# A change to a kernel

A Trainium2 kernel in raw Bass. Each change is traced through the code before it is run; then its result is given, and at the end why.

## The inputs

From the reference program:

~~~python
D_MODEL = 1024
BATCH = 1
SEQ = 512
DEPTH = 2
N_MEM = 256
BLOCK_Q = 128
MIX_WIDTH = D_MODEL
MEM_WIDTH = D_MODEL // 4
MAIN_WIDTH = MIX_WIDTH - MEM_WIDTH
MEM_HEADS = 4
MEM_DIM = MEM_WIDTH // MEM_HEADS
MLA_V = 64
MLA_HEADS = MAIN_WIDTH // MLA_V
MLA_NOPE = 64
MLA_ROPE = 32
MLA_QK = MLA_NOPE + MLA_ROPE
Q_LORA = 384
KV_LORA = 256
ROPE_THETA = 10000.0
MAX_POS_OFFSET = 4096
FOX_DIM = 64
FOX_HEADS = MAIN_WIDTH // FOX_DIM
EPS = 1e-6
N_A = (DEPTH + 1) // 2
N_B = DEPTH // 2
A_IN = Q_LORA + KV_LORA + MLA_ROPE + MEM_WIDTH + MIX_WIDTH
B_IN = 3 * MAIN_WIDTH + FOX_HEADS + MEM_WIDTH + MIX_WIDTH
CHUNK = 64
HGRN_BLOCK = 16
SB_BLOCK = 128
N_EVEN = (DEPTH + 1) // 2
N_ODD = DEPTH // 2
A_HEADS = 4
A_DK = 128
A_DV = 128
A_QK = A_HEADS * A_DK
A_V = A_HEADS * A_DV
B_HEADS = 4
B_HD = 128
B_WIDTH = B_HEADS * B_HD
P_EVEN = 2 * A_QK + 2 * A_V + 3 * B_WIDTH
MIX_EVEN = A_V + B_WIDTH
C_HEADS = 8
C_DQK = 64
C_DV = 128
C_QK = C_HEADS * C_DQK
C_V = C_HEADS * C_DV
def setup_inputs(seed=0):
    out = dict(first_inputs(seed))
    for name, value in second_inputs(seed + 1).items():
        if name != "x":
            out[name + "_2"] = value
    return out
def setup_inputs(seed=0):
    import zlib
    import numpy as np
    out = dict(_drawn_inputs(seed))
    spreads = {}
    factors = {'norm_pre': 2.839,
     'norm_post': 4.898,
     'mem_norm': 8.0,
     'q_norm_a': 6.825,
     'kv_norm_a': 4.431,
     'ada_b_2': 2.892,
     'norm_mix_g_2': 8.0,
     'norm_ffn_g_2': 8.0,
     'hgrn_norm_g_2': 8.0,
     'odd_conv_b_2': 64.0,
     'odd_norm_g_2': 64.0,
     'ffn_conv_b_2': 21.402,
     'final_g_2': 8.195,
     'odd_conv_w_2': 5.505}
    for name, (base, spread) in spreads.items():
        noise = np.random.default_rng([zlib.crc32(name.encode()), seed]).standard_normal(out[name].shape)
        drawn = base * np.exp(spread * noise) if base else spread * noise
        out[name] = jnp.asarray(drawn.astype(out[name].dtype))
    for name, factor in factors.items():
        out[name] = (out[name] * factor).astype(out[name].dtype)
    return out
~~~

## The kernel

This version passes the check below. Parts that the changes do not touch are left out, as marked.

~~~python
from contextlib import ExitStack
import numpy as np
import concourse.bass as bass
from concourse import mybir
P = 128
S = 512
NB = S // P
D = 1024
KT = D // P
M = 256
DEPTH = 2
EPS = 1e-6
HEADS = 12
MEM_HEADS = 4
Q_LORA, KV_LORA, ROPE, NOPE = 384, 256, 32, 64
MLA_SCALE = float(NOPE + ROPE) ** -0.5
HD = 64
MAIN = HEADS * HD
# ... lines 19 to 23 left out
GROUP = 32
RING = 3
SPLIT = 2
CHUNK = 256
# ... lines 28 to 38 left out
WIDE = [S - P * j for j in range(NB)]
OFF = [0, 512, 896, 1152]
# ... lines 41 to 62 left out
C_ID, C_ONE, C_NINCL, C_NONE, C_CAUSAL, C_ROT, C_FREQ = 0, 128, 256, 384, 512, 640, 768
C_COLS = 769
HG_LEVELS = [1, 2, 4, 8, 16, 32, 64]
def constants():
# ... lines 67 to 79 left out
    c[:, C_FREQ] = np.tile(freq, 2 * P // ROPE)
# ... lines 81 to 85 left out
    before = np.where(t <= s, -1e30, 0.0).astype(np.float32)
    return np.concatenate([c, m.reshape(P, -1), before], axis=1)
def weight_plan(a):
# ... lines 89 to 91 left out
    plan = []
    ada = [("ada", c[1], KT, CHUNK) for l in range(DEPTH) for c in k8("ada", a["ada_w_2"][l], 0, 6 * D)]
    def add(chunks, behind=()):
        for n, c in enumerate(chunks):
            plan.append(c)
            for _ in range(behind[n] if n < len(behind) else 0):
                plan.append(ada.pop(0))
    for l in range(DEPTH):
        add(k8("mem.v", a["w_mem_kv"][l], M, 2 * M))
    for l in reversed(range(DEPTH)):
        add(k8("mem.k", a["w_mem_kv"][l], 0, M))
    w = a["w_in_a"][0]
    add(k8("in_a.cq", w, 0, 256) + k8("in_a.cq", w, 256, 512) + k8("in_a.kr", w, 512, 672)
# ... lines 105 to 114 stand in the diff
    add(gates[:1] + k8("in_b.f", w, 3 * MAIN, 3 * MAIN + P))
    add(k8("in_b.v", w, 2 * MAIN, 3 * MAIN) + k8("in_b.qm", w, 2316, 2572) + gates[1:] + k8("in_b.q", w, 0, MAIN)
        + k8("in_b.k", w, MAIN, 2 * MAIN), 13 * (1,))
    add(k8("out_b", a["w_out"][1], 0, D), (0, 1, 1, 1))
    w = a["even_w_in_2"][0]
    for name, lo, behind in (("qa", 0, (0, 1)), ("fa", 512, (1, 1)), ("ia", 1024, (1, 1)), ("qb", 2048, ()), ("kb", 2560, ()),
                          ("vb", 3072, ()), ("ga", 1536, (1, 1))):
        add(k8("even." + name, w, lo, lo + 512), behind)
# ... lines 123 to 160 left out
        self.eng, self.seen = eng, {}
    def wait_ge(self, sem, value):
        if self.seen.get(sem.name, 0) < value:
            self.eng.wait_ge(sem, value)
            self.seen[sem.name] = value
class Chain:
    def __init__(self, eng, sem):
        self.eng, self.sem, self.n = eng, sem, 0
    def step(self, ins):
        ins.then_inc(self.sem, 1)
# ... lines 171 to 176 left out
def two_block_kernel(nc, a, out):
    plan = weight_plan(a)
# ... lines 179 to 181 left out
    with ExitStack() as ctx:
# ... lines 183 to 189 left out
        ring = sb("ring", [P, RING, KT * CHUNK])
# ... lines 191 to 211 left out
        wh = sb("wh", [P, SPLIT, KT * CHUNK], F32R)
        wl = sb("wl", [P, SPLIT, KT * CHUNK], F32R)
# ... lines 214 to 223 left out
        ropes = slice(NOPE, NOPE + ROPE)
        rot4 = consts[:, C_ROT:C_ROT + P]
        rot = rot4[ropes, ropes]
# ... lines 227 to 235 left out
        xa = pair("xa", 0, 16, KT, S)
# ... lines 237 to 239 left out
        cq, ckv = at("cq", 48, 3, S), at("ckv", 54, 2, S)
        cqs, ckvs, kr = pair("cqs", 80, 86, 3, S), pair("ckvs", 92, 96, 2, S), at("kr", 100, S)
        rt, qr = at("rt", 48, 4, S), at("qr", 106, HEADS * ROPE // P, S)
        qf, kf = at("qf", 0, HEADS, S), at("kf", 24, HEADS, S)
        v1 = at("v1", 48, NB, MAIN)
        gate = at("gate", 60, KT, S)
# ... lines 246 to 292 left out
        landed = [sem(f"chunk_landed{n}") for n in range(RING)]
        filled = sem("banks_filled")
        emptied = {"act": sem("emptied_by_act"), "dve": sem("emptied_by_dve"),
# ... lines 296 to 298 left out
        wh_ready, wl_ready, w_part = sem("weights_high_part"), sem("weights_low_part"), sem("chunk_part_used")
# ... lines 300 to 327 left out
        post_scaled, mem_normed, cq_normed = sem("post_scaled"), sem("mem_normed"), sem("cq_normed")
# ... lines 329 to 331 left out
        tiles, index, chunks, rotation = [], {}, [], []
        released, tile_chunk, mark = [], [], {}
        def wait_emptied(eng, key):
            _, owner, nth, _ = tiles[index[key]]
            eng.wait_ge(emptied[owner], nth + 1)
# ... lines 337 to 347 left out
        def _(eng):
# ... lines 349 to 351 left out
            def free(n):
                _, who, nth, _ = tiles[n]
                if who in emptied:
                    pe.wait_ge(emptied[who], nth + 1)
                else:
                    pe.wait_ge(*who)
            def bank(key, owner):
                if len(rotation) >= ROT:
                    free(rotation[-ROT])
                rotation.append(len(tiles))
                return opened(key, owner, banks[(len(rotation) - 1) % ROT])
# ... lines 363 to 369 left out
            def warm(count, aside=False, n=S):
                if not count:
                    return
                if aside:
                    pe.wait_ge(ssq_taken, counts["hn"])
                elif len(rotation) >= ROT:
                    free(rotation[-ROT])
                b = ssq_bank if aside else banks[len(rotation) % ROT]
                for _ in range(count):
                    eng.matmul(b[:, 0:n], ident, consts[:, 0:n], start=True, stop=True)
# ... lines 380 to 392 left out
            def done(ins):
                ins.then_inc(filled, 1)
            def chunk(stage):
                n = len(chunks)
                name, _, kt, cols = plan[n]
                assert name == stage, (name, stage)
                chunks.append("pe")
                while len(chunks) < len(plan) and plan[len(chunks)][0] == "ada":
                    chunks.append("ada")
                    counts["ada"] += 1
                m = len(released)
                released.append(None)
                pe.wait_ge(wl_ready, m + 1)
                return m, [v[:, m % SPLIT, 0:kt * cols].rearrange("p (t n) -> p t n", t=kt) for v in (wh, wl)]
            def chunk_done(m, part=None):
                released[m] = (filled, len(tiles)) if part is None else (w_part, part)
            def ada_sums(lag):
                while counts["sum"] < counts["ada"] - lag:
                    j = counts["sum"]
                    pe.wait_ge(ada_done, j + 1)
                    taken = sum(j >= n for n in ADA_UNTIL)
                    if taken:
                        pe.wait_ge(mod_ready, taken)
                    for half in range(2):
                        mm = eng.matmul(mod_bank[:, 2 * j + half:2 * j + half + 1],
                                        acc[:, j % ACC, half * P:(half + 1) * P], ones[:, 0:1], start=True, stop=True)
                    mm.then_inc(ada_summed, 1)
                    counts["sum"] += 1
# ... lines 421 to 426 left out
            def features(key, owner, ws, cols, xs, kts, ready, n=S):
                b = bank(key, owner)
                for k in range(kts):
                    pe.wait_ge(xl_ready, SPLIT_AT[ready] + k + 1)
                    mm = three(b[0:cols.stop - cols.start, 0:n], ws, cols, xs, k, slice(0, n), k == 0, k == kts - 1)
                done(mm)
            def tokens(key, owner, ws, cols, xs, kts, blk, ready):
                b = bank(key, owner)
                pe.wait_ge(xl_ready, SPLIT_AT[ready] + kts)
                for k in range(kts):
                    mm = three(b[:, 0:cols.stop - cols.start], ws, cols, xs, k, slice(blk * P, (blk + 1) * P),
                               k == 0, k == kts - 1, swap=True)
                done(mm)
# ... lines 440 to 444 left out
            def norm_spread(last_use, groups=NB):
                k = counts["spread"]
                b = bank(("rs", k), last_use)
                pe.wait_ge(rstd_ready, k + 1)
                rows = groups * GROUP
                for g in range(groups):
                    pick = ident[0:rows, g * GROUP:g * GROUP + 1].to_broadcast([rows, P])
                    mm = eng.matmul(b[:, g * P:(g + 1) * P], pick, var[0:rows, k % 2, :], start=(g == 0), stop=(g == groups - 1),
                                    skip_group_check=True)
                done(mm)
                counts["spread"] += 1
            def ssq(t, total):
                i = counts["sq"]
                pe.wait_ge(sq_ready, i + 1)
                if t == 0:
                    pe.wait_ge(ssq_taken, counts["hn"])
                    counts["hn"] += 1
                group_sums(sq[:, i % 2, :], range(NB), t == 0, t == total - 1).then_inc(sq_used, 1)
                counts["sq"] += 1
# ... lines 464 to 472 left out
            def wide(keys, owner, ws, xs, kts, ready, n=S, behind=None):
                bs = [bank(key, owner) for key in keys]
                for k in range(kts):
                    pe.wait_ge(xl_ready, SPLIT_AT[ready] + k + 1)
                    for t, b in enumerate(bs):
                        mm = three(b[:, 0:n], ws, slice(t * P, (t + 1) * P), xs, k, slice(0, n), k == 0, k == kts - 1)
                        if k == kts - 1:
                            done(mm)
                    if behind is not None:
                        behind(k)
            def project(stage, nchunks, owner, ready, xs, tok=False, lag=None, fill=0, t=0):
                warm(fill)
                for _ in range(nchunks):
                    m, ws = chunk(stage)
                    cols = ws[0].shape[2]
                    if tok:
                        for b in range(NB):
                            tokens((stage, t, b), owner, ws, slice(0, cols), xs, KT, b, ready)
                        t += 1
                    elif cols == CHUNK:
                        wide([(stage, t), (stage, t + 1)], owner, ws, xs, KT, ready)
                        t += 2
                    else:
                        features((stage, t), owner, ws, slice(0, cols), xs, KT, ready)
                    chunk_done(m)
                    if lag is not None:
                        ada_sums(lag)
# ... lines 500 to 555 left out
            for b in range(2):
                done(joint(bank(("ktok", b), "act"), (both(kwh), both(kwl)), b, range(KT)))
                if b == 0:
                    norm_spread((scaled, KT))
            def turn_keys():
                for l in range(DEPTH):
                    kb_ = bank(("kT", l), "act")
# ... lines 563 to 568 left out
                    done(t)
            for c in range(2):
                m, ws = chunk("in_a.cq")
                wide([("cq", 2 * c + t) for t in range(2)], "act", ws, xa, KT, "x_a")
                chunk_done(m)
                if c == 0:
                    turn_keys()
                ada_sums(1)
            m, ws = chunk("in_a.kr")
            features(("cq", 4), "act", ws, slice(0, P), xa, KT, "x_a")
            features(("kr",), "act", ws, slice(P - NOPE, P + ROPE), xa, KT, "x_a")
# ... lines 580 to 599 stand in the diff
                m, ws = chunk("q_nope")
# ... lines 601 to 621 stand in the diff
                        wait_emptied(pe, (("in_a.qm", "in_b.qm")[l], 1))
                        wait_emptied(pe, ("kT", DEPTH - 1))
                    for g, blocks in enumerate(BLOCKS):
                        b = bank(("s", l, h, g), "act")
                        for i in blocks:
                            kd, n, at_col = (NOPE + ROPE, HD + 2)[l], keys(h, i), column(h, i)
                            first, last = i == blocks[0], i == blocks[-1]
                            if h < HEADS:
                                eng.matmul(b[:, at_col:at_col + n], qf[0:kd, h, i * P:n], kf[0:kd, h, 0:n],
# ... lines 631 to 633 left out
                            else:
                                g_ = h - HEADS
                                rows = slice(HD * (g_ % 2), HD * (g_ % 2) + HD)
# ... lines 637 to 639 left out
                        done(mm)
                def transposes(h):
                    par = h % 2
                    for g, blocks in enumerate(BLOCKS):
                        b = bank(("t", l, h, g), "dve" if g == 2 else "act")
# ... lines 645 to 651 left out
                                to = column(h, i) + j * P
                                t = eng.transpose(b[:, to:to + P], probs[:, par, src:src + P], ident)
                        done(t)
                def apply(pair, part):
                    heads = (2 * pair, 2 * pair + 1)
                    if part == 0:
                        if pair:
# ... lines 659 to 664 stand in the diff
                    else:
                        opened(("o", l, pair), "dve", ssq_bank)
                    nk = NB if heads[0] < HEADS else 2
                    for j in applied(pair, part):
                        first = j * P if heads[0] < HEADS else 0
                        for h in heads:
                            o = ssq_bank[HD * (h % 2):HD * (h % 2) + HD, first:S]
                            at_col = j * turned(h) + first
                            if h < HEADS:
                                v = v1[:, j, h * HD:(h + 1) * HD]
                            else:
                                v = vm[:, l, j, (h - HEADS) * HD:(h - HEADS + 1) * HD]
                            mm = eng.matmul(o, v, probsT[:, h % TURNED, at_col:at_col + S - first], start=(j == 0),
                                            stop=(j == nk - 1))
                    if part:
                        done(mm)
                stage, ready = ("out_a", "out_b")[l], ("y_a", "y_b")[l]
                places = {}
                def outputs(c, m, ws, ts, ks):
                    for k in ks:
                        pe.wait_ge(xl_ready, SPLIT_AT[ready] + k + 1)
                        for t in ts:
# ... lines 687 to 689 left out
                                       k == KT - 1)
                            if k == KT - 1:
                                opened_at(places[c, t], (stage, 2 * c + t), "act")
                                tile_chunk[-1] = m
                                done(mm)
                for h in range(16):
                    scores(h)
# ... lines 697 to 703 stand in the diff
                first = chunk(stage)
                outputs(0, *first, range(2), range(5))
                transposes(15)
                outputs(0, *first, range(2), range(5, 7))
                apply(7, 0)
                apply(7, 1)
                second = chunk(stage)
                outputs(1, *second, range(1), range(6))
                outputs(0, *first, range(2), range(7, KT))
                chunk_done(first[0])
                ada_sums(1)
                outputs(1, *second, range(1), range(6, KT))
                outputs(1, *second, range(1, 2), range(KT))
                chunk_done(second[0])
                ada_sums(1)
# ... lines 719 to 726 stand in the diff
                for c in range(2, 4):
                    m, ws = chunk(stage)
                    if c < 3:
                        wide([(stage, 2 * c + t) for t in range(2)], "act", ws, ys, KT, ready)
                    else:
                        for t in range(2):
                            features((stage, 2 * c + t), "act", ws, slice(t * P, (t + 1) * P), ys, KT, ready)
                    chunk_done(m)
                    ada_sums(1)
                ssq_summed()
                warm(2)
                norm_spread((post_scaled, KT * (l + 1)))
                warm(1)
                if l == 0:
                    return
                for t in range(KT):
                    ssq(t, KT)
                    warm(int(t < KT - 1), n=S // 2)
                warm(2)
                norm_spread((scaled, KT * (l + 1)))
                warm(3)
            out_first(0)
            m, ws = chunk("in_b.gate")
            wide([("in_b.gate", t) for t in range(2)], "dve", ws, xb, KT, "x_b", behind=lambda k: ssq(k, KT))
            chunk_done(m)
            m, ws = chunk("in_b.f")
            features(("f",), "dve", ws, slice(0, P), xb, KT, "x_b")
            chunk_done(m)
            k = counts["spread"]
            norm_spread("act")
            b = bank(("token_rs",), "act")
            done(eng.matmul(b[:, 0:NB], var[:, k % 2, :], ident.rearrange("p (g r) -> p g r", r=GROUP)[:, :, 0],
                            start=True, stop=True))
            ada_sums(1)
            project("in_b.v", 3, "act", "x_b", xb, tok=True, lag=1)
            project("in_b.qm", 1, "dve", "x_b", xb, lag=1)
# ... lines 763 to 769 stand in the diff
            attention(1)
            out_first(1)
            ada_sums(0)
            for name in ("qa", "fa"):
                project("even." + name, 2, "act", "x_even", xe, lag=1)
            project("even.ia", 2, "act", "x_even", xe, tok=True, lag=1)
            ada_sums(0)
            def level(name, lhs, rhs):
                for h in range(HG_HEADS):
                    b = bank(name + (h,), "dve")
# ... lines 780 to 783 left out
                    done(mm)
# ... lines 785 to 790 left out
            def outer(n):
                pe.wait_ge(hx_ready, n + 1)
                for h in range(HG_HEADS):
                    b = bank(("lv", n, h), "dve")
# ... lines 795 to 1055 left out
        def take(eng, key, owner):
            n = index[key]
            assert tiles[n][1] == owner
            eng.wait_ge(filled, n + 1)
            return tiles[n][3]
# ... lines 1061 to 1064 left out
        def transposed(eng, who, l, h, owner):
            for g in (0, 1) if owner == "act" else (2,):
# ... lines 1067 to 1069 left out
                for i in BLOCKS[g]:
# ... lines 1071 to 1074 left out
                    dst = rows.rearrange("p (j n) -> p j n", j=nk)[:, :, skip * P:(skip + 1) * P]
                    ins = eng.activation(dst, src, ACT.Copy) if owner == "act" else eng.tensor_copy(dst, src)
                ins.then_inc(emptied[owner], 1)
        @block.sync
        def _(eng):
# ... lines 1080 to 1083 left out
            for n, (name, src, kt, cols) in enumerate(plan):
                if n == DEPTH:
                    eng.dma_start(x_tok[:], a["x"][0].rearrange("(b p) d -> p b d", p=P)).then_inc(loaded_x, 16)
                if n >= RING:
                    user = chunks[n - RING]
                    sp.wait_ge({"pe": wl_ready, "ada": ada_done, "mem": mem_low}[user], chunks[:n - RING + 1].count(user))
                dst = ring[:, n % RING, 0:kt * cols].rearrange("p (t n) -> p t n", t=kt)
                if len(src.shape) == 4:
                    for t in range(kt):
                        eng.dma_start(dst[:, t, :].rearrange("p (h n) -> p h n", h=src.shape[2]), src[:, t]
                                      ).then_inc(landed[n % RING], 16)
                    continue
                eng.dma_start(dst, src).then_inc(landed[n % RING], 16)
# ... lines 1097 to 1103 left out
        def _(eng):
# ... lines 1105 to 1108 left out
            pe_at = [n for n, c in enumerate(plan) if c[0] not in ("ada", "mem.v", "mem.k")]
            load_vectors(eng, 0)
            eng.dma_start(bf[0:HEADS, 0:1], a["b_f"].rearrange("a h -> h a")).then_inc(loaded_p, 16)
            eng.dma_start(bf[0:16, 1:2], a["odd_gate_b_2"].rearrange("a h -> h a")).then_inc(loaded_p, 16)
            eng.dma_start(pos_i[:, :], a["positions"][0].partition_broadcast(P)).then_inc(loaded_p, 16)
            def split_weights(upto):
                while used["w"] < min(upto, len(released)):
                    m = used["w"]
                    n = pe_at[m]
                    act.wait_ge(*(released[m - SPLIT] if m >= SPLIT else (filled, mark["mem.v"])))
                    act.wait_ge(landed[n % RING], landing[n])
                    w = plan[n][2] * plan[n][3]
                    h = w // 2 if m in halved else 0
                    eng.activation(wh[:, m % SPLIT, h:w], ring[:, n % RING, h:w], ACT.Copy).then_inc(wh_ready, 1)
                    used["w"] += 1
            def split_half(m):
                n = pe_at[m]
                act.wait_ge(*released[m - SPLIT])
                act.wait_ge(landed[n % RING], landing[n])
                h = plan[n][2] * plan[n][3] // 2
                eng.activation(wh[:, m % SPLIT, 0:h], ring[:, n % RING, 0:h], ACT.Copy).then_inc(wh_half, 1)
                halved.append(m)
            def empty(key, out, func=ACT.Copy, part=None, owner="act", **kw):
                split_weights(tile_chunk[index[key]] + 2)
                b = take(act, key, owner)
                eng.activation(out, b[:, :] if part is None else b[part], func, **kw).then_inc(emptied[owner], 1)
            def high(src, dst, sem_in=None, value=0):
                if sem_in is not None:
                    act.wait_ge(sem_in, value)
                eng.activation(dst, src, ACT.Copy).then_inc(xh_ready, 1)
# ... lines 1139 to 1164 left out
            def split_memory(n, dst):
                act.wait_ge(landed[n % RING], landing[n])
                eng.activation(dst, ring[:, n % RING, :], ACT.Copy).then_inc(mem_high, 1)
# ... lines 1168 to 1170 left out
            def empty_memory(key, out):
                b = take(act, key, "act")
                eng.activation(out, b[:, :].rearrange("p (l n) -> p l n", l=DEPTH), ACT.Copy).then_inc(emptied["act"], 1)
# ... lines 1174 to 1185 left out
            for k in range(KT):
                wait_emptied(act, ("xT", k))
                square(x[:, k, :])
                if k == 3:
                    split_weights(1)
            split_weights(2)
            root()
            empty_memory(("ktok", 0), ktok[:, 0, :].rearrange("p (l n) -> p l n", l=DEPTH))
            high_normed(tmp_a, xa, range(4))
            empty_memory(("ktok", 1), ktok[:, 1, :].rearrange("p (l n) -> p l n", l=DEPTH))
            high_normed(tmp_a, xa, range(4, KT))
            for t in range(5):
                dst = cq[:, t, :] if t < 3 else ckv[:, t - 3, :]
                empty(("cq", t), dst)
                if t == 1:
                    for l in range(DEPTH):
                        empty(("kT", l), km[:, l, :, :].rearrange("p c m -> p (c m)"))
                    act.wait_ge(angle_ready, 1)
                    eng.activation(sin[:, :], sin[:, :], ACT.Sin).then_inc(sin_ready, 1)
                    eng.activation(cos[:, :], cos[:, :], ACT.Sin).then_inc(sin_ready, 1)
                    load_roots()
# ... lines 1207 to 1217 stand in the diff
                high(ckv[:, t, :], ckvs[0][:, t, :], cq_normed, 3 + t + 1)
            eng.activation(cs[:, :], vecs[:, 0:KT], ACT.Silu).then_inc(cs_ready, 1)
            act.wait_ge(const_ready, 2)
            for t in range(KT):
# ... lines 1222 to 1240 stand in the diff
                        for g, blocks in enumerate(BLOCKS):
                            b = take(act, ("s", l, h, g), "act")
                            act.wait_ge(nmx_ready, (l * 16 + h) * 3 + g + 1)
                            if h >= 2:
                                peek(act, ("t", l, h - 2, 2))
                            for i in blocks:
                                n, c, po = keys(h, i), column(h, i), packed(h, i)
                                ins = eng.activation(probs[:, par, po:po + n], b[:, c:c + n], ACT.Exp,
# ... lines 1249 to 1254 stand in the diff
                        wait_emptied(act, ("o", l, t))
                        high(gate[:, t, :], ys[0][:, t, :])
                    if h == 16:
                        transposed(eng, act, l, h - 1, "act")
            attention(0)
            def out_first(l):
                stage = ("out_a", "out_b")[l]
                wait_emptied(act, ("o", l, KT - 1))
                high(gate[:, KT - 1, :], ys[0][:, KT - 1, :])
                load_roots()
                for t in range(KT):
                    split_weights(tile_chunk[index[(stage, t)]] + 2)
                    b = take(act, (stage, t), "act")
                    square(b[:, :], t)
                    eng.activation(o1[:, t, :], b[:, :], ACT.Copy, scale=vec("norm_post", KT * l + t)
                                   ).then_inc(emptied["act"], 1)
                split_weights(tile_chunk[index[(stage, KT - 1)]] + 3)
                root()
                for t in range(KT):
                    if t in SHARED[l]:
                        act.wait_ge(x_shared, SHARED[l].index(t) + 1)
                    else:
                        act.wait_ge(x_added, l * KT + t + 1 - sum(u < t for u in SHARED[l]))
                    if l == 0:
                        eng.activation(xb[0][:, t, :], x[:, t, :], ACT.Copy, scale=vec("norm_pre", KT + t)
# ... lines 1280 to 1291 left out
            eng.activation(rows_rs, b[:, :], ACT.Copy).then_inc(emptied["act"], 1)
            empty(("token_rs",), token_rs[:, :], part=(slice(0, P), slice(0, NB)))
            def silu(t):
                split_weights(tile_chunk[index[("in_b.gate", t)]] + 2)
                wait_emptied(act, ("in_b.gate", t))
                eng.activation(gate[:, t, :], gate[:, t, :], ACT.Silu).then_inc(silu_done, 1)
# ... lines 1298 to 1312 left out
            for t in range(2, KT):
# ... lines 1314 to 1316 left out
                for h in (2 * t - 4, 2 * t - 3):
                    eng.dma_start(qf[HD:HD + 1, h, :], frow[h:h + 1, 3, :]).then_inc(frows_moved, 16)
                    eng.dma_start(kf[HD + 1:HD + 2, h, :], frow[h:h + 1, 4, :]).then_inc(frows_moved, 16)
# ... lines 1320 to 1337 left out
            for t in range(4):
# ... lines 1339 to 1341 left out
                eng.activation(hk[:, t, :], b[:, :], ACT.Sigmoid, scale=-1.0).then_inc(emptied["act"], 1)
# ... lines 1343 to 1352 left out
            for h in range(HG_HEADS):
                b = take(act, ("ho", h), "act")
                eng.activation(hq[:, h, :], b[:, :], ACT.Square).then_inc(sq_heads, 1)
                eng.activation(hk[:, h, :], b[:, :], ACT.Copy).then_inc(emptied["act"], 1)
# ... lines 1357 to 1444 left out
            for g in range(NB):
                ins = eng.activation(floors[g * GROUP:g * GROUP + 8, :], grow[6][0:8, g * P:(g + 1) * P], ACT.Exp,
                                     scale=-2.0)
            ins.then_inc(floor_rows, 1)
# ... lines 1449 to 1458 left out
            def head_square(h):
# ... lines 1460 to 1463 left out
                eng.activation(ho[:, h, :], b[:, :], ACT.Copy).then_inc(emptied["act"], 1)
            for h in range(ML_HEADS):
# ... lines 1466 to 1468 left out
                for j in range(NB):
                    ins = eng.activation(dec[h % 2][:, OFF[j]:OFF[j] + WIDE[j]], ho[:, h, j * P:S], ACT.Relu,
                                         bias=ngcol[:, j, h:h + 1])
                ins.then_inc(dec_arg, 1)
# ... lines 1473 to 1492 left out
        def _(eng):
# ... lines 1494 to 1497 left out
            def ada_steps(count):
                for _ in range(count):
# ... lines 1500 to 1503 left out
                    dve.wait_ge(landed[n % RING], landing[n])
# ... lines 1505 to 1508 left out
                    for k in range(1, KT):
                        ins = eng.scalar_tensor_tensor(out=s, in0=w[:, k, :], scalar=cs[:, k:k + 1], in1=s,
# ... lines 1511 to 1513 left out
                        else:
                            ins.then_inc(ada_done, 1)
                    used["ada"] += 1
            def add_squares(pair):
                i = used["squares"]
                dve.wait_ge(sq_ready, i + 2)
                if pair == 0:
                    ins = eng.tensor_tensor(sq_sum[:, :], sq[:, i % 2, :], sq[:, (i + 1) % 2, :], ALU.add)
                else:
                    dve.wait_ge(sq_added, used["pairs"])
                    chain.link(eng.tensor_tensor(sq_sum[:, :], sq_sum[:, :], sq[:, i % 2, :], ALU.add))
                    ins = eng.tensor_tensor(sq_sum[:, :], sq_sum[:, :], sq[:, (i + 1) % 2, :], ALU.add)
                ins.then_inc(sq_added, 1)
# ... lines 1527 to 1551 left out
            def low(src, dst, shift=None):
# ... lines 1553 to 1556 left out
                if shift is None:
                    eng.tensor_tensor(lo, src, hi, ALU.subtract).then_inc(xl_ready, 1)
# ... lines 1559 to 1580 left out
            def empty(key, out, part=None):
                b = take(dve, key, "dve")
                eng.tensor_copy(out, b[:, :] if part is None else b[part]).then_inc(emptied["dve"], 1)
# ... lines 1584 to 1589 left out
            def low_memory(n, hi, lo):
                dve.wait_ge(mem_high, n + 1)
                eng.tensor_tensor(lo, ring[:, n % RING, :], hi.bitcast(F32), ALU.subtract).then_inc(mem_low, 1)
# ... lines 1593 to 1640 left out
            def turned_parts(key, src, par, rows):
                b = take(dve, key, "dve")
                dve.wait_ge(sin_ready, 2)
                eng.tensor_tensor(rt[rows, par, :], b[rows, :], sin[rows, :], ALU.mult).then_inc(emptied["dve"], 1)
# ... lines 1645 to 1648 left out
            eng.tensor_tensor(kr[ropes, :], rt[ropes, 1, :], rt[ropes, 3, :], ALU.add).then_inc(kr_ready, 1)
# ... lines 1650 to 1659 left out
            def attention(l):
                def outputs(pair):
# ... lines 1662 to 1664 left out
                    else:
                        wait_emptied(dve, ("in_a.gate", KT - 1))
                    eng.tensor_tensor(gate[:, pair, :], b[:, :], gate[:, pair, :], ALU.mult
                                      ).then_inc(emptied["dve"], 1)
# ... lines 1669 to 1724 left out
            def empty_scaled(key, dst, part=slice(0, P)):
                take(dve, key, "dve")
                scaled_rows(key, dst, part).then_inc(emptied["dve"], 1)
# ... lines 1728 to 1748 left out
            for name, dst, scale in (("in_b.q", qf, HD ** -0.5), ("in_b.k", kf, 1.0)):
                if dst is kf:
                    dve.wait_ge(frows_moved, 16 * 2 * HEADS)
                for t in range(6):
# ... lines 1753 to 1756 left out
                    scaled_rows((name, t), dst[0:HD, 2 * t + 1, :], slice(HD, P), scale).then_inc(emptied["dve"], 1)
# ... lines 1758 to 1777 left out
            eng.tensor_tensor(lbt[:, 0, :], lb_in, lb_in, ALU.subtract).then_inc(lb_diff, 1)
# ... lines 1779 to 1785 left out
            def masked(key, n, last=None):
                for h in range(HG_HEADS):
# ... lines 1788 to 1791 left out
                    eng.copy_predicated(at_d[:, h, :].rearrange("p (b t) -> p b t", b=NB), mk,
                                        b[:, :].rearrange("p (b t) -> p b t", b=NB)).then_inc(emptied["dve"], 1)
# ... lines 1794 to 1796 left out
            def level(n):
# ... lines 1798 to 1801 left out
                _, qr = halves(hq, half)
# ... lines 1803 to 1807 left out
                eng.tensor_tensor(xr, qr, pfr, ALU.mult).then_inc(hx_ready, 1)
# ... lines 1809 to 1836 left out
            def head_variances():
                b = take(dve, ("hs",), "dve")
                eng.tensor_scalar(hrs, b[:, 0:P], 1.0 / P, EPS, ALU.mult, ALU.add).then_inc(emptied["dve"], 1)
                wait_emptied(dve, ("hs",))
                eng.reciprocal(hrs, hrs).then_inc(hg_var, 1)
            def head_norm(h):
                b = take(dve, ("hr", h), "dve")
                eng.scalar_tensor_tensor(out=hk[:, h, :], in0=b[:, :], scalar=vec("hgrn_norm_g_2", h),
                                         in1=hk[:, h, :], op0=ALU.mult, op1=ALU.mult).then_inc(emptied["dve"], 1)
# ... lines 1846 to 1849 left out
            def softplus(h):
# ... lines 1851 to 1853 left out
                for j in range(3):
# ... lines 1855 to 1857 left out
                    ins = eng.scalar_tensor_tensor(out=soft[:, c], in0=b[:, 0:n], scalar=0.0, in1=lnb[:, c],
                                                   op0=ALU.max, op1=ALU.add)
                ins.then_inc(soft_ready, 1)
# ... lines 1861 to 1871 left out
            def out_second(stage, l, part, summed=True, steps=()):
                for t in range(KT):
# ... lines 1874 to 1876 left out
                    eng.scalar_tensor_tensor(out=x[:, t, :], in0=b[:, :], scalar=mod[:, col:col + 1],
                                             in1=x[:, t, :], op0=ALU.mult, op1=ALU.add).then_inc(emptied["dve"], 1)
# ... lines 1879 to 1883 left out
            def ffn(l):
# ... lines 1885 to 1898 left out
                for part, (lo, hi) in enumerate(FFN_PARTS):
                    for t0 in range(lo, hi + 1, 2):
# ... lines 1901 to 1910 left out
                        if t0 < hi:
                            for t in (t0, t0 + 1):
# ... lines 1913 to 1915 left out
                                eng.tensor_tensor(prod[:, t % 2, :], b[:, :], gel[t % 2][:], ALU.mult
                                                  ).then_inc(emptied["dve"], 1)
# ... lines 1918 to 1926 left out
            eng.tensor_tensor(gr[4], gr[0], gr[6], ALU.subtract).then_inc(grows_ready, 1)
# ... lines 1928 to 1934 left out
            for t in range(KT):
# ... lines 1936 to 1939 left out
                for k in range(1, 4):
                    ins = eng.scalar_tensor_tensor(out=u, in0=qk_raw[:, t, k:k + S], scalar=wcol(k, t), in1=u,
# ... lines 1942 to 1944 left out
                    else:
                        ins.then_inc(qk_conv, 1)
# ... lines 1947 to 1950 left out
            eng.tensor_scalar(ngcol.rearrange("p a b -> p (a b)"), b[:, 0:NB * ML_HEADS], -1.0, None, ALU.mult
                              ).then_inc(emptied["dve"], 1)
            dve.wait_ge(floor_rows, 1)
            eng.tensor_scalar(floors, floors, EPS, None, ALU.mult).then_inc(floor_rows, 1)
            for h in range(ML_HEADS):
                dve.wait_ge(dec_masked, h + 1)
                W = dec[h % 2]
                for j in range(3):
# ... lines 1959 to 1961 left out
                    eng.scalar_tensor_tensor(out=W[:, c], in0=b[:, 0:n], scalar=64.0 ** -0.5, in1=W[:, c],
                                             op0=ALU.mult, op1=ALU.mult).then_inc(emptied["dve"], 1)
# ... lines 1964 to 1971 left out
            for h in range(ML_HEADS + 1):
                if h < ML_HEADS:
                    b = take(dve, ("yb", h), "dve")
                    dve.wait_ge(gated, h + 1)
                    eng.scalar_tensor_tensor(out=og[:, h, :], in0=b[:, :], scalar=vec("odd_norm_g_2", h),
                                             in1=og[:, h, :], op0=ALU.mult, op1=ALU.mult).then_inc(emptied["dve"], 1)
# ... lines 1978 to 1987 left out
        def _(eng):
            pool = Engine(eng)
            low_done = [0]
            pe_at = [n for n, c in enumerate(plan) if c[0] not in ("ada", "mem.v", "mem.k")]
            def low_weights(upto):
                while low_done[0] < min(upto, len(released)):
                    m = low_done[0]
                    n = pe_at[m]
                    w = plan[n][2] * plan[n][3]
                    h = w // 2 if m in halved else 0
                    if h:
                        pool.wait_ge(wh_half, halved.index(m) + 1)
                        eng.tensor_tensor(wl[:, m % SPLIT, 0:h], ring[:, n % RING, 0:h],
                                          wh[:, m % SPLIT, 0:h].bitcast(F32), ALU.subtract)
                    pool.wait_ge(wh_ready, m + 1)
                    eng.tensor_tensor(wl[:, m % SPLIT, h:w], ring[:, n % RING, h:w],
                                      wh[:, m % SPLIT, h:w].bitcast(F32), ALU.subtract).then_inc(wl_ready, 1)
                    low_done[0] += 1
            load_vectors(eng, 1)
            low_weights(1)
            wait_emptied(pool, ("xT", KT - 1))
            eng.dma_start(masks_f[:], a["const_f32"][:, C_COLS:]).then_inc(loaded_masks, 16)
            low_weights(tile_chunk[index[("in_a.gate", KT - 1)]] + 2)
            peek(pool, ("in_a.gate", KT - 1))
# ... lines 2012 to 2021 stand in the diff
                        eng.tensor_scalar(w, w, rinv[:, par, i:i + 1], None, ALU.mult).then_inc(probs_ready, 1)
            def residual(l):
                for t in SHARED[l]:
                    pool.wait_ge(post_scaled, l * KT + t + 1)
                    eng.tensor_tensor(x[:, t, :], x[:, t, :], o1[:, t, :], ALU.add).then_inc(x_shared, 1)
            attention(0)
            low_weights(tile_chunk[index[("out_a", KT - 1)]] + 3)
            pool.wait_ge(xl_ready, SPLIT_AT["x_b"] + KT)
            for t in (qf, kf):
                eng.dma_start(t[HD:HD + 2, :, :].rearrange("p h s -> p (h s)").rearrange("p (r c) -> p r c", c=P),
                              a["const_f32"][0:2 * HEADS * NB, C_ONE:C_ONE + P].rearrange("(p r) c -> p r c", p=2)
                              ).then_inc(frows_set, 16)
            attention(1)
            low_weights(mark["att1"] + 5)
            residual(1)
            pool.wait_ge(mod_ready, 1)
            low_weights(mark["att1"] + 6)
# ... lines 2039 to 2050 left out
            def triangle(v, op, last):
                for j in range(NB):
                    d = v[:, OFF[j]:OFF[j] + P]
                    ins = eng.affine_select(out=d, in_=d, compare_op=op, fill=0.0, base=0, pattern=[[1, P]],
                                            channel_multiplier=-1)
                ins.then_inc(last, 1)
# ... lines 2057 to 2062 left out
            def zero_pads(first):
                pool.wait_ge(scaled, first)
                for n in range(2):
                    ins = eng.memset(a_raw[n][:, 0:2], 0.0)
                ins.then_inc(pads, 1)
# ... lines 2068 to 2112 left out
~~~

## The check

Each version is built for the chip and then run in the instruction-level simulator with its race detector on. The run must end, and the outputs must be finite and agree with the reference within bounds. A version can fail by a data race, a semaphore race, a deadlock, NaN or inf, wrong values, a read of memory that it has not written, or a refusal by the build. The simulator fills memory that was never written with NaN and refuses most reads of bytes that still belong to an earlier tile.

## Change 1, to the kernel above

~~~diff
--- before.py
+++ after.py
@@ -105,10 +105,10 @@
         + k8("in_a.qm", w, 672, 928))
     add(k8("in_a.gate", w, 928, 1952))
     q = a["w_q_up_a"][0].rearrange("(t p) (h n) -> p t h n", p=P, n=NOPE + ROPE)
-    add([("q_rope", q[:, :, :, NOPE:], 3, HEADS * ROPE), ("q_nope", q[:, :, 0:8, 0:NOPE], 3, 8 * NOPE),
-         ("q_nope", q[:, :, 8:HEADS, 0:NOPE], 3, (HEADS - 8) * NOPE)])
     kv = a["w_kv_up_a"][0].rearrange("(t p) (h n) -> p t h n", p=P, n=NOPE + HD)
-    add([("kv_up", kv[:, :, :, 0:NOPE], 2, MAIN), ("kv_up", kv[:, :, :, NOPE:NOPE + HD], 2, MAIN)])
+    add([("q_rope", q[:, :, :, NOPE:], 3, HEADS * ROPE), ("kv_up", kv[:, :, :, 0:NOPE], 2, MAIN),
+         ("q_nope", q[:, :, 0:8, 0:NOPE], 3, 8 * NOPE),
+         ("q_nope", q[:, :, 8:HEADS, 0:NOPE], 3, (HEADS - 8) * NOPE), ("kv_up", kv[:, :, :, NOPE:NOPE + HD], 2, MAIN)])
     add(k8("out_a", a["w_out"][0], 0, D), (0, 1, 1, 1))
     w = a["w_in_b"][0]
     gates = k8("in_b.gate", w, 2572, 3596)
@@ -580,20 +580,37 @@
             chunk_done(m)
             ada_sums(1)
             project("in_a.qm", 1, "act", "x_a", xa, lag=1)
-            for t in range(3):
-                ssq(t, 3)
-            for t in range(2):
-                ssq(t, 2)
-            warm(1)
-            norm_spread((cq_normed, 3))
-            norm_spread((cq_normed, 5))
-            b = bank(("krot",), "dve")
-            wait_emptied(pe, ("kr",))
-            done(eng.matmul(b[ropes, :], rot, kr[ropes, :], start=True, stop=True))
-            project("in_a.gate", 4, "act", "x_a", xa, lag=1, fill=3)
+            def low_rank_sums(k):
+                if k < 3:
+                    return
+                if k < 6:
+                    ssq(k - 3, 3)
+                else:
+                    ssq(k - 6, 2)
+            def low_rank_spread(k):
+                if k in (2, 4):
+                    norm_spread((cq_normed, (3, 5)[k // 2 - 1]))
+                elif k == 6:
+                    b = bank(("krot",), "dve")
+                    wait_emptied(pe, ("kr",))
+                    done(eng.matmul(b[ropes, :], rot, kr[ropes, :], start=True, stop=True))
+            for c in range(4):
+                m, ws = chunk("in_a.gate")
+                wide([("in_a.gate", 2 * c + t) for t in range(2)], "act", ws, xa, KT, "x_a",
+                     behind=(low_rank_sums, low_rank_spread, None, None)[c])
+                chunk_done(m)
+                ada_sums(1)
             m, ws = chunk("q_rope")
             for j in range(3):
                 features(("qr", j), "act", ws, slice(j * P, (j + 1) * P), cqs, 3, "cq")
+            chunk_done(m)
+            m, ws = chunk("kv_up")
+            for t in range(6):
+                features(("k", 2 * t), "act", ws, slice(t * P, (t + 1) * P), ckvs, 2, "ckv")
+                if t % 2:
+                    b = bank(("qrot", t // 2), "dve")
+                    wait_emptied(pe, ("qr", t // 2))
+                    done(eng.matmul(b[:, :], rot4, qr[:, t // 2, :], start=True, stop=True))
             chunk_done(m)
             h = 0
             for pairs in (4, 2):
@@ -601,21 +618,13 @@
                 for j in range(pairs):
                     features(("q", h), "act", ws, slice(j * P, (j + 1) * P), cqs, 3, "cq")
                     h += 2
-                    if h <= 6:
-                        b = bank(("qrot", h // 2 - 1), "dve")
-                        wait_emptied(pe, ("qr", h // 2 - 1))
-                        done(eng.matmul(b[:, :], rot4, qr[:, h // 2 - 1, :], start=True, stop=True))
                 chunk_done(m)
-            m, ws = chunk("kv_up")
-            for t in range(6):
-                features(("k", 2 * t), "act", ws, slice(t * P, (t + 1) * P), ckvs, 2, "ckv")
-            chunk_done(m)
-            m, ws = chunk("kv_up")
-            for c in range(2):
-                for blk in range(NB):
-                    tokens(("v", c, blk), "act", ws, slice(384 * c, 384 * (c + 1)), ckvs, 2, blk, "ckv")
-            chunk_done(m)
-            mark["att0"] = len(released)
+            def last_values():
+                m, ws = chunk("kv_up")
+                for c in range(2):
+                    for blk in range(NB):
+                        tokens(("v", c, blk), "act", ws, slice(384 * c, 384 * (c + 1)), ckvs, 2, blk, "ckv")
+                chunk_done(m)
             def attention(l):
                 def scores(h):
                     if h == HEADS:
@@ -659,6 +668,9 @@
                             wait_emptied(pe, ("o", l, pair - 1))
                         else:
                             pe.wait_ge(ssq_taken, counts["hn"])
+                            if l == 0:
+                                for c in range(2):
+                                    wait_emptied(pe, ("v", c, NB - 1))
                         for h in heads:
                             for g in range(3):
                                 wait_emptied(pe, ("t", l, h, g))
@@ -697,7 +709,11 @@
                     if h >= 3:
                         apply((h - 3) // 2, (h - 3) % 2)
                     if h == 1:
-                        warm((6, 9)[l], aside=True)
+                        if l == 0:
+                            last_values()
+                        else:
+                            warm(4, aside=True)
+                        mark[f"att{l}"] = len(released)
                     if h >= 1:
                         transposes(h - 1)
                 apply(6, 1)
@@ -719,8 +735,8 @@
             pe.wait_ge(const_ready, 4)
             pe.wait_ge(kf_ready, 16)
             pe.wait_ge(rope_done, HEADS)
-            for c in range(2):
-                wait_emptied(pe, ("v", c, NB - 1))
+            wait_emptied(pe, ("k", HEADS - 2))
+            wait_emptied(pe, ("q", HEADS - 2))
             attention(0)
             def out_first(l):
                 stage, ready = ("out_a", "out_b")[l], ("y_a", "y_b")[l]
@@ -763,7 +779,6 @@
             project("in_b.gate", 3, "dve", "x_b", xb, lag=1, t=2)
             project("in_b.q", 3, "dve", "x_b", xb, lag=1)
             project("in_b.k", 3, "dve", "x_b", xb, lag=1)
-            mark["att1"] = len(released)
             for s in range(3):
                 wait_emptied(pe, ("in_b.v", s, NB - 1))
             pe.wait_ge(frows_moved, 16 * 2 * HEADS)
@@ -1207,11 +1222,13 @@
             empty(("kr",), kr[ropes, :], part=(ropes, slice(0, S)))
             for t in range(2):
                 empty(("in_a.qm", t), qm[:, t, :])
+            split_weights(tile_chunk[index[("in_a.gate", 0)]] + 2)
             for t in range(5):
                 wait_emptied(act, ("cq", t))
                 square(cq[:, t, :] if t < 3 else ckv[:, t - 3, :])
             root()
             root()
+            split_weights(tile_chunk[index[("in_a.gate", 0)]] + 3)
             for t in range(3):
                 high(cq[:, t, :], cqs[0][:, t, :], cq_normed, t + 1)
             for t in range(2):
@@ -1222,19 +1239,17 @@
                 empty(("in_a.gate", t), gate[:, t, :], ACT.Silu)
             for j in range(3):
                 empty(("qr", j), qr[:, j, :])
-            for name, dst in (("q", qf), ("k", kf)):
+            for name, dst in (("k", kf), ("q", qf)):
                 for h in range(0, HEADS, 2):
                     split_weights(tile_chunk[index[(name, h)]] + 2)
                     b = take(act, (name, h), "act")
                     eng.activation(dst[0:NOPE, h, :], b[0:NOPE, :], ACT.Copy)
                     eng.activation(dst[0:NOPE, h + 1, :], b[NOPE:P, :], ACT.Copy).then_inc(emptied["act"], 1)
             act.wait_ge(rope_done, HEADS)
-            for c in range(2):
-                for blk in range(NB):
-                    empty(("v", c, blk), v1[:, blk, 384 * c:384 * (c + 1)], part=(slice(0, P), slice(0, 384)))
             def attention(l):
-                split_weights(mark[f"att{l}"] + 2)
                 for h in range(16 + 1):
+                    if h == 2:
+                        split_weights(mark[f"att{l}"] + 2)
                     if h < 16:
                         par = h % 2
                         scale = (MLA_SCALE, 1.0)[l] if h < HEADS else HD ** -0.5
@@ -1249,6 +1264,12 @@
                                                      bias=nmx[:, par, i:i + 1], scale=scale,
                                                      accum_out=rsum[:, par, i:i + 1])
                             ins.then_inc(emptied["act"], 1)
+                    if l == 0 and h == 1:
+                        for c in range(2):
+                            for blk in range(NB):
+                                b = take(act, ("v", c, blk), "act")
+                                eng.activation(v1[:, blk, 384 * c:384 * (c + 1)], b[:, 0:384], ACT.Copy
+                                               ).then_inc(emptied["act"], 1)
                     if 1 <= h < 16:
                         transposed(eng, act, l, h - 1, "act")
                     for t in EARLY.get(h, ()):
@@ -2012,10 +2033,22 @@
             pool.wait_ge(kr_ready, 1)
             eng.dma_start(kf[ropes, :, :], kr[ropes, :].unsqueeze(1).to_broadcast([ROPE, HEADS, S])
                           ).then_inc(kf_ready, 16)
+            def low_quarter(m, part):
+                n = pe_at[m]
+                w = plan[n][2] * plan[n][3] // 4
+                c = slice(part * w, part * w + w)
+                pool.wait_ge(wh_ready, m + 1)
+                ins = eng.tensor_tensor(wl[:, m % SPLIT, c], ring[:, n % RING, c], wh[:, m % SPLIT, c].bitcast(F32),
+                                        ALU.subtract)
+                if part == 3:
+                    ins.then_inc(wl_ready, 1)
+                    low_done[0] += 1
             def attention(l):
-                low_weights(mark[f"att{l}"] + 2)
+                low_weights(mark[f"att{l}"])
                 for h in range(16):
                     par = h % 2
+                    if 3 <= h < 11:
+                        low_quarter(mark[f"att{l}"] + (h - 3) // 4, (h - 3) % 4)
                     pool.wait_ge(rinv_ready, l * 16 + h + 1)
                     for i in range(NB - 1):
                         w = probs[:, par, packed(h, i):packed(h, i) + keys(h, i)]
~~~

### Trace

1. Hunks in diff order.
   - Plan: the first `kv_up` chunk moves ahead of both `q_nope` chunks; it uses `ring`, `wh`, `wl`.
   - PE front: the five `ssq`, two `norm_spread` and `krot` move inside the first two `in_a.gate` `wide` calls as `behind` callbacks; `filled`, the rotation banks and `ssq_bank` are touched.
   - PE: keys before queries; `qrot` tiles sit among the `k` tiles.
   - PE: values go into `last_values()`, issued at h == 1 of `attention(0)`; `mark["att0"]` and `mark["att1"]` are set there.
   - PE: `apply` with pair 0 waits for `("v", c, NB - 1)`. The waits before `attention(0)` become k and q.
   - ACT: two extra `split_weights`; k emptied before q; values emptied at h == 1; the attention split moves to h == 2.
   - Pool: `low_weights(mark)` plus eight `low_quarter` pieces at h = 3..10.

2. Plan order against PE calls. `chunk` asserts the stage name. The new calls are `q_rope`, `kv_up`, `q_nope` twice, `kv_up` in `last_values`, then `out_a`. The plan lists the same order, and the key chunk (`kv[..., 0:NOPE]`) is the first `kv_up`. Closed.

3. Callback counts. `low_rank_sums` for k = 3, 4, 5 calls `ssq(0..2, 3)`, and for k = 6, 7 `ssq(0..1, 2)`: five squares in the old order. `low_rank_spread` at k = 2 takes `(3, 5)[0]` and at k = 4 `(3, 5)[1]`; k = 6 opens `krot`. Values are right.

4. Tile numbering. A consumer does `eng.wait_ge(filled, n + 1)` with `n = index[key]`, and `done` adds one to `filled` whichever tile finished. So the count is valid only if tiles finish in the order in which they are opened. `bank` does `rotation.append(len(tiles))` and then `opened(...)`, so the number is given at opening. `outputs` shows the care needed: it calls `opened_at(places[c, t], ...)` immediately before `done(mm)`, and `apply` opens `("o", l, pair)` only in its finishing part. Does the new callback keep that order?
   - Second gate chunk, c = 1: `wide` runs `bs = [bank(key, owner) for key in keys]` first. Call the number of gate 2 N; gate 3 is N+1.
   - k = 2: `norm_spread` opens rs0 as N+2 and its `done` raises `filled` from N to N+1.
   - k = 4: rs1 is N+3; `filled` becomes N+2.
   - k = 6: `krot` is N+4; `filled` becomes N+3.
   - k = 7: gate 2 and gate 3 finish; `filled` becomes N+4, N+5.
   The order is not kept. The earlier use, `behind=lambda k: ssq(k, KT)`, opens no tile, so it had no such effect.

5. What each waiter needs. By the `take` rule rs0 needs `filled >= N+3`, which arrives only with `krot`'s matmul; rs1 needs N+4, which arrives only with gate 2's last matmul; `krot` needs N+5. The lines where the DVE takes the rs tiles are left out, but the rs tiles are released by `cq_normed`, and `filled` is the only completion signal their matmuls carry.

6. Can PE reach `krot`'s matmul without rs1 being consumed? Opening `krot` runs `free(rotation[-ROT])`. `ROT`'s definition is left out; a bound follows from PSUM. The Trainium skill's PSUM page gives 8 banks of 512 fp32 per partition. `ssq_bank` is used over a whole bank (`range(NB)` groups, and `o` up to column S), and `mod_bank` holds persistent sums, so the rotation most plausibly has six banks.
   - The rotation before `krot` ends qm0, qm1, g0, g1, g2, g3, rs0, rs1. With ROT = 6, `rotation[-6]` is g0, owner "act", so PE waits until ACT has emptied gate 0.
   - ACT program order: `high(cq..., cq_normed, t + 1)`, then `high(ckv[:, t, :], ..., cq_normed, 3 + t + 1)`, up to `cq_normed >= 5`, and only afterwards the loop with `empty(("in_a.gate", t), ...)`.
   - `cq_normed` can reach 3 only after rs0 is taken at `filled >= N+3`, and 5 only after rs1 at N+4.
   - `filled` stands at N+2 while PE waits on g0.
   The cycle is: PE `krot` bank → ACT gate 0 → `cq_normed` 5 → DVE rs0/rs1 → `filled` N+3 → PE `krot`. With a smaller ROT the stop comes earlier: ROT = 5 makes rs1's bank wait for g0.

7. Would a larger rotation save it? With seven banks `krot` would free qm1, which ACT empties before the squares, so PE would go on. Then DVE gets rs1 at N+4, and ACT's gate 3 wait is `filled >= N+2`, already met, while gate 3 finishes at N+5. `split_weights` for that chunk asks only for the release of an earlier one. ACT would then read gate 3's bank unordered with PE's last matmuls: a PSUM race. The numbering fault remains either way.

8. Gate chunk 0: its callback `ssq` writes `ssq_bank` and opens no tile. `sq_ready` comes from ACT squares of `cq`, which follow `split_weights(gate0 + 2)`; that asks for the release of the preceding `in_a.qm` chunk, already issued. Next `split_weights(gate0 + 3)` needs gate chunk 0 released, whose `ssq` calls need only the squares before it and DVE's `sq_used`/`ssq_taken` side. No cycle is visible there.

9. Values. `v1` at 48 overlaps `rt` at 48; ACT keeps `act.wait_ge(rope_done, HEADS)` before attention, so the later value writes come after the ropes. The first `apply` is at h == 3 and waits for `("v", c, NB - 1)`, the last of each half; ACT empties them in order. Closed.

10. Pool quarters. `low_quarter` waits `wh_ready >= m + 1`, ACT splits those chunks by h == 2, and all four parts precede one `wl_ready` increment. GpSimd touches only SBUF here. The quarters run at h = 3..10, ahead of `chunk(stage)` after h = 15. `wl` slot reuse follows `wh_ready`, which waits on `released[m - SPLIT]`. Closed.

11. Weighing. The tile-order break is certain from printed lines. With at most six rotating banks it stops PE at the `krot` bank, or earlier, on every schedule; the PSUM race appears only if seven banks rotated. The forecast is a hang in the second `in_a.gate` chunk, with PE, ACT and DVE waiting on one another.

Verdict before the run: it deadlocks (chance of passing: 6 in 100).

### Result

The version deadlocked.

~~~text
DeadlockException: Deadlock detected!
simulate(): machine quiescent with 44 timeline(s) still parked — deadlock:
  core 0 I-10105: parked on SemWait { wait: SyncWait { sync_type: semaphore, id: 122, ant_name: Some("weights_low_part"), wait_mode: sem_ge_imm, wait_value: Some(8), wait_reg: None }, receive_overhead_ns: 0 }
  core 0 I-10657: parked on SemWait { wait: SyncWait { sync_type: semaphore, id: 191, ant_name: Some("cq_normed"), wait_mode: sem_ge_imm, wait_value: Some(1), wait_reg: None }, receive_overhead_ns: 8 }
  core 0 I-12763: parked on SemWait { wait: SyncWait { sync_type: semaphore, id: 111, ant_name: Some("banks_filled"), wait_mode: sem_ge_imm, wait_value: Some(37), wait_reg: None }, receive_overhead_ns: 7 }
[cut]
~~~

## Trying a fix

Steps 4 to 6 found it. `cq_normed` 1 is ACT's first `high`; `banks_filled` 37 is likely the DVE at rs0, whose N+3 needs `krot`. `weights_low_part` 8 is likely SP's ring wait, downstream of ACT. The rest is cut. Spreads must finish before gates 2 and 3 open.

~~~diff
--- before.py
+++ after.py
@@ -588,16 +588,17 @@
                 else:
                     ssq(k - 6, 2)
-            def low_rank_spread(k):
-                if k in (2, 4):
-                    norm_spread((cq_normed, (3, 5)[k // 2 - 1]))
-                elif k == 6:
-                    b = bank(("krot",), "dve")
-                    wait_emptied(pe, ("kr",))
-                    done(eng.matmul(b[ropes, :], rot, kr[ropes, :], start=True, stop=True))
+            def low_rank_spread():
+                norm_spread((cq_normed, 3))
+                norm_spread((cq_normed, 5))
+                b = bank(("krot",), "dve")
+                wait_emptied(pe, ("kr",))
+                done(eng.matmul(b[ropes, :], rot, kr[ropes, :], start=True, stop=True))
             for c in range(4):
                 m, ws = chunk("in_a.gate")
                 wide([("in_a.gate", 2 * c + t) for t in range(2)], "act", ws, xa, KT, "x_a",
-                     behind=(low_rank_sums, low_rank_spread, None, None)[c])
+                     behind=(low_rank_sums, None, None, None)[c])
                 chunk_done(m)
+                if c == 0:
+                    low_rank_spread()
                 ada_sums(1)
             m, ws = chunk("q_rope")
~~~

Each spread and `krot` now finishes right after it opens, so numbers follow completion. With six rotating banks they reuse those of cq 4, kr and qm 0, all emptied before the squares; gate 3 is the first to need gate 0. The five sums stay behind gate chunk 0. The main risk is a hidden fault later: Pool's quarters delay `wl_ready` until h = 6 and 10, and an unprinted `ada` wait may depend on it. Chance of passing: 66 in 100.

The patched version passed the check.

The run bears out the numbering fault and that the patch cures it; the patched version was not run on a chip. "Spreads must finish before gates 2 and 3 open" is too strong: numbering each gate tile just before its `done`, as `outputs` does, would also keep the order. Given up is the overlap of both spreads and `krot` with the second gate chunk; the squares' sums keep theirs. The bank reuse in the forecast rests on a guessed `ROT`.

## Why change 1 failed

The rule comes from three printed lines: `bank` numbers a tile at opening, `take` waits for `filled` ≥ n + 1, and `done` only adds one. Completions must therefore follow the numbering. The misnumbering makes the consumers of rs0, rs1 and `krot` wait for a later completion; it becomes a hang because PE, before that completion, waits for a bank that ACT empties only after `cq_normed` 5 (step 6). Which bank that is rests on the left-out `ROT`, and PE's own parked wait is not among the printed lines. Before the change both spreads and `krot` finished before any gate tile was opened, and the only printed `behind`, the `ssq` one, opens no tile. The waits are real semaphores in the code, so a chip would hang too (not run).

The trace in hindsight. The forecast was right. Steps 4 and 5 found the numbering fault, and they hold; step 6 closed the cycle, with the guess named below.

Step 8 is wrong in an aside: it lists `sq_used` among the needs of `ssq` and gives it to the DVE, but `ssq` itself raises `sq_used` on PE and waits only for `sq_ready` and `ssq_taken`. The verdict does not rest on it.

Step 6 rested on a guess, "most plausibly has six banks", and step 5 rested on left-out DVE lines. The result settles that PE stopped before a 37th completion, so step 7's seven-bank race likely did not occur. The patched version does not depend on the guess for its numbering: no gate tile is open while the spreads and `krot` run.

To carry over. When work is slipped into a loop whose tiles are already opened, and consumers wait on one counter of completions, check that every tile still finishes in the order in which it was numbered.
